# A change to a kernel

A Trainium2 kernel in Tile. Each change is traced through the code before it is run; then its result is given, and at the end why.

## The inputs

From the reference program:

~~~python
D_MODEL = 1024
BATCH = 1
SEQ = 1024
DEPTH = 1
RET_HEADS = 4
RET_DK = 256
RET_DV = 512
RET_CHUNK = 128
RET_QK_W = RET_HEADS * RET_DK
RET_V_W = RET_HEADS * RET_DV
ATT_GROUPS = ((128, 1), (512, 4), (2048, 16))
N_ATT_GROUPS = len(ATT_GROUPS)
ATT_HEADS_PER_GROUP = 4
ATT_HEAD_DIM = 128
ATT_GROUP_W = ATT_HEADS_PER_GROUP * ATT_HEAD_DIM
N_ATT_HEADS = N_ATT_GROUPS * ATT_HEADS_PER_GROUP
REL_BUCKETS = 32
REL_MAX_DIST = 2048
D_FF = 4 * D_MODEL
N_BRANCHES = 2
RMS_EPS = 1e-6
GN_EPS = 1e-5
ROPE_BASE = 10000.0
IN_SIZES = ([RET_QK_W, RET_QK_W, RET_V_W, RET_V_W]
            + [ATT_GROUP_W] * (3 * N_ATT_GROUPS)
            + [D_MODEL] * N_BRANCHES)
IN_COLS = sum(IN_SIZES)
IN_OFFSETS = [sum(IN_SIZES[:i + 1]) for i in range(len(IN_SIZES) - 1)]
kernel_name = "hybrid_retention_dilated_attn_block"
_drawn_inputs = setup_inputs
def setup_inputs(seed: int = 0) -> dict:
    key = jax.random.key(seed)
    ks = jax.random.split(key, 18)
    nrm = jax.random.normal
    f32 = jnp.float32
    return {
        "x": nrm(ks[0], (BATCH, SEQ, D_MODEL), f32),
        "c": nrm(ks[1], (BATCH, D_MODEL), f32),
        "w_ada": nrm(ks[2], (DEPTH, D_MODEL, 6 * D_MODEL), f32) * D_MODEL ** -0.5,
        "b_ada": nrm(ks[3], (DEPTH, 6 * D_MODEL), f32) * 0.02,
        "norm1_g": 1.0 + 0.02 * nrm(ks[4], (DEPTH, D_MODEL), f32),
        "w_in": nrm(ks[5], (DEPTH, D_MODEL, IN_COLS), f32) * D_MODEL ** -0.5,
        "rel_bias": nrm(ks[6], (REL_BUCKETS, N_ATT_HEADS), f32) * 0.5,
        "ret_gn_g": 1.0 + 0.02 * nrm(ks[7], (DEPTH, RET_V_W), f32),
        "ret_gn_b": 0.02 * nrm(ks[8], (DEPTH, RET_V_W), f32),
        "w_ret_out": nrm(ks[9], (DEPTH, RET_V_W, D_MODEL), f32) * RET_V_W ** -0.5,
        "w_att_out": nrm(ks[10], (DEPTH, ATT_GROUP_W, D_MODEL), f32) * ATT_GROUP_W ** -0.5,
        "w_o": nrm(ks[11], (DEPTH, D_MODEL, D_MODEL), f32) * D_MODEL ** -0.5,
        "norm2_g": 1.0 + 0.02 * nrm(ks[12], (DEPTH, D_MODEL), f32),
        "w_ff1": nrm(ks[13], (DEPTH, D_MODEL, D_FF), f32) * D_MODEL ** -0.5,
        "w_ff2": nrm(ks[14], (DEPTH, D_FF, D_MODEL), f32) * D_FF ** -0.5,
        "norm_f_g": 1.0 + 0.02 * nrm(ks[15], (D_MODEL,), f32),
    }
def setup_inputs(seed=0):
    import zlib
    import numpy as np
    out = dict(_drawn_inputs(seed))
    spreads = {}
    factors = {'norm1_g': 5.291,
     'ret_gn_g': 21.418,
     'ret_gn_b': 21.525,
     'norm2_g': 13.749,
     'norm_f_g': 21.063,
     'rel_bias': 14.762}
    for name, (base, spread) in spreads.items():
        noise = np.random.default_rng([zlib.crc32(name.encode()), seed]).standard_normal(out[name].shape)
        drawn = base * np.exp(spread * noise) if base else spread * noise
        out[name] = __import__('jax').numpy.asarray(drawn.astype(out[name].dtype))
    for name, factor in factors.items():
        out[name] = (out[name] * factor).astype(out[name].dtype)
    return out
~~~

## The kernel

This version passes the check below. Parts that the changes do not touch are left out, as marked.

~~~python
import itertools
import math
from contextlib import ExitStack
import numpy as np
import concourse.bass as bass
import concourse.tile as tile
from concourse import mybir
from concourse._compat import with_exitstack
F32 = mybir.dt.float32
F32R = mybir.dt.float32r
AF = mybir.ActivationFunctionType
ALU = mybir.AluOpType
AX = mybir.AxisListType
P = 128
D = 1024
S = 1024
NK = D // P
H = 4
C = 128
NC = S // C
# ... lines 21 to 37 left out
VC_N1 = 0
VC_N2 = 8
VC_NF = 16
VC_BADA = 24
# ... lines 42 to 47 left out
        self.steps = []
        self.marks = []
    def mark(self):
        self.marks.append(sum(len(loads) for loads, _, _ in self.steps))
    def add(self, body, loads=(), manual=False):
        self.steps.append((list(loads), body, manual))
# ... lines 54 to 58 left out
        def issue(hold=None):
            state["hold"] = hold or state["hold"]
            while state["issued"] < min(state["hold"], state["used"] + self.depth):
                i = state["issued"]
                raw = self.pool.tile([P, 1024], F32, tag="raw", name=f"raw{i}")
                src = flat[i][0]
                nc.sync.dma_start(raw if len(src.shape) == 2 else raw.rearrange("p (a b) -> p a b", a=src.shape[1]), src)
                raws[i] = raw
                state["issued"] += 1
# ... lines 68 to 70 left out
        def prepare(s, room, only=False):
            if s >= len(self.steps):
                return
            loads = self.steps[s][0]
            while len(results[s]) < len(loads):
                prep = loads[len(results[s])][1]
                if getattr(prep, "weight", False):
                    if room == 0:
                        return
                    room -= 1
                elif only:
                    return
                if state["used"] not in raws:
                    return
                results[s].append(prep(raws.pop(state["used"])))
                state["used"] += 1
                issue()
        def following(s, mine, steps=2):
# ... lines 89 to 99 left out
        for s, (loads, body, manual) in enumerate(self.steps):
# ... lines 101 to 111 left out
def block_kernel(ctx, tc, io, stop=None, dbg=None):
    nc = tc.nc
    ctx.enter_context(tc.manual_schedule())
    def fv(t):
        return t.bitcast(F32)
    dram = ctx.enter_context(tc.tile_pool(name="dram", bufs=1, space=bass.MemoryType.DRAM))
    cst = ctx.enter_context(tc.tile_pool(name="cst", bufs=1))
    wraw = ctx.enter_context(tc.tile_pool(name="wraw", bufs=3))
    whl = ctx.enter_context(tc.tile_pool(name="whl", bufs=3))
# ... lines 121 to 132 left out
    def ps_s(name, shape=(P, 512)):
        return PS["p"].tile(list(shape), F32, tag="s", bufs=PS["n"], name=name)
    vec = cst.tile([P, VC_W], F32, name="vec")
    ct = cst.tile([P, CS_W], F32, name="ct")
    mods = cst.tile([P, 48], F32, name="mods")
    a1 = cst.tile([P, NK], F32, name="a1")
# ... lines 139 to 145 left out
    ones = ct[:, CS_ONE:CS_ONE + 1]
    mhalf = ct[:, CS_MH:CS_MH + 8]
    SH1, SC1, G1, SH2, SC2, G2 = (8 * i for i in range(6))
    steps = Steps(nc, wraw, 3)
    def split_w(raw):
        hi = whl.tile([P, 1024], F32R, tag="wh", name=raw.name + "h")
        lo = whl.tile([P, 1024], F32R, tag="wl", name=raw.name + "l")
# ... lines 153 to 155 left out
    split_w.weight = True
    def mm3(outs, w, xs, first, last, skip=False):
        wh, wl = w
        for o, (xh, xl) in zip(outs, xs):
            nc.tensor.matmul(o, wl, xh, start=first, stop=False, skip_group_check=skip)
        for o, (xh, xl) in zip(outs, xs):
            nc.tensor.matmul(o, wh, xl, start=False, stop=False, skip_group_check=skip)
        for o, (xh, xl) in zip(outs, xs):
            nc.tensor.matmul(o, wh, xh, start=False, stop=last, skip_group_check=skip)
    def wk(w, k):
        return w[0][:, k * P:(k + 1) * P], w[1][:, k * P:(k + 1) * P]
    ORDER = ("11", "s1", "s3", "s2", "12", "22", "s4")
# ... lines 168 to 175 left out
        def prep(self, *items):
            for q, n in items:
                b11, b12 = self.raw[q, 1][:, :512], self.raw[q, 1][:, 512:]
                b21, b22 = self.raw[q, 2][:, :512], self.raw[q, 2][:, 512:]
                if self.low and self.low[:2] == (q, {"s2": "s1", "s4": "s2"}.get(n)):
                    self.flush()
                if n[0] == "s":
                    if n == "s1":
                        self.s[q] = self.sums(f"{self.name}s{q}")
                    src = self.s[q][:, int(n == "s3")]
                    x, y = {"s1": (b21, b22), "s2": (src, b11), "s3": (b21, b11), "s4": (src, b12)}[n]
                    nc.vector.tensor_add(src, x, y)
                else:
                    src = {"11": b11, "12": b12, "22": b22}[n]
                kind = self.slots.pop(0)
                t = self.place(kind, f"{self.name}w{q}{n}")
                nc.scalar.copy(t[:, :512], src)
                self.flush()
                self.low = q, n, t, src
                self.w[q, n] = t, kind
        def flush(self):
            if self.low:
                _, _, t, src = self.low
                self.low = None
                nc.vector.tensor_sub(t[:, 512:], src, fv(t[:, :512]))
        def mm(self, q, n, ms=range(4)):
# ... lines 202 to 232 left out
        def run(self, items, sums, before=lambda q, n: None, after=lambda q, n: None, ahead=lambda q, n: False,
                rate=lambda q: 9, between=lambda q, n: None):
# ... lines 235 to 251 left out
    right0 = r0.enter_context(tc.tile_pool(name="right0", bufs=1, side="right"))
    cb = right0.tile([P, 1024], F32, name="cb")
    hpool_ctx = ExitStack()
    hpool = hpool_ctx.enter_context(tc.tile_pool(name="hpool", bufs=1))
    hh = [hpool.tile([P, S], F32R, name=f"hh{k}") for k in range(NK)]
    hl = [hpool.tile([P, S], F32R, name=f"hl{k}") for k in range(NK)]
    def halves(h, l):
        return [(h[:, :512], l[:, :512]), (h[:, 512:], l[:, 512:])]
    hx = [halves(hh[k], hl[k]) for k in range(NK)]
    decay = right0.tile([P, H * C], F32, name="decay")
    cs = right0.tile([P, 2, S], F32, name="cossin")
    x_ctx = ExitStack()
# ... lines 264 to 281 stand in the diff
        accs = [acc, *more]
        for i, t in enumerate(accs):
            for b in range(nb):
                nc.tensor.matmul(ss[:, b:b + 1], t[:, b * P:(b + 1) * P], ones, start=i == 0 and (b == 0 or not more),
                                 stop=i + 1 == len(accs), skip_group_check=bool(more))
# ... lines 287 to 289 left out
    def rstd_of(ss, name, pool):
        nb = ss.shape[1]
        rs = pool.tile([P, 8], F32, tag="rs", bufs=2, name=name + "rs")
        nc.vector.tensor_scalar(rs[:, :nb], ss, 1.0 / D, RMS_EPS, op0=ALU.mult, op1=ALU.add)
        nc.gpsimd.tensor_tensor(rs[:, :nb], rs[:, :nb], mhalf[:, :nb], op=ALU.pow)
        return rs
    def rstd_bcast(rs, b0, nb, name):
        rb = ps_s(name + "rb")
        for b in range(nb):
            nc.tensor.matmul(rb[:, b * P:(b + 1) * P], rs[:, b0 + b:b0 + b + 1].to_broadcast([P, P]),
                             ident, start=True, stop=True)
        return rb[:, :nb * P]
    bs1 = xpool.tile([P, NK], F32, name="bs1")
# ... lines 303 to 352 stand in the diff
        r = bias_cut(rows, g)[:12]
        nc.scalar.copy(r, ps)
    def bias_out(g):
        nc.sync.dma_start(brow_d[g], bias_cut(rows, g)[:12])
        for a in range(4):
            src = brow_d[g][4 * g + a:4 * g + a + 1]
            nc.sync.dma_start(bias_d[g][a], src.to_broadcast([P, 384]))
    def mod1(k, parts=(SC1, SH1)):
        for i in parts:
            i += k
            t = early[i]
            nc.vector.scalar_tensor_tensor(t, t, 1.0, cb, op0=ALU.mult, op1=ALU.mult, accum_out=mods[:, i:i + 1])
    def mod_prep(i):
        def prep(raw):
            nc.vector.scalar_tensor_tensor(raw, raw, 1.0, cb, op0=ALU.mult, op1=ALU.mult,
                                           accum_out=mods[:, i:i + 1])
            nc.vector.tensor_add(mods[:, i:i + 1], mods[:, i:i + 1], vec[:, VC_BADA + i:VC_BADA + i + 1])
# ... lines 370 to 389 stand in the diff
            mm3(outs, wk(w, k), hx[k], k == 0, k == NK - 1)
    def proj_gen(ps, w):
        for k in range(NK):
            proj_mm(ps, w, [k])
            yield
    def at(gen, n, call):
        for i, _ in enumerate(gen):
# ... lines 397 to 400 left out
        for _ in gen:
# ... lines 402 to 404 left out
        for i, _ in enumerate(main):
# ... lines 406 to 411 left out
    R = {}
    def open_ret():
        x_ctx.close()
        R["p"] = ret_ctx.enter_context(tc.tile_pool(name="ret", bufs=1, reuse_waits="tile"))
# ... lines 416 to 418 left out
    yt_d = {n: [dram.tile([P, 2, 512], F32, name=f"y{n}{h}") for h in range(H)] for n in ("t1", "t2", "t3", "t4")}
# ... lines 420 to 433 left out
        s1, s2, s3, s4 = (d[f"s{i}"][j] for i in (1, 2, 3, 4))
        def add(out, x):
            nc.gpsimd.dma_start(out, x, accum_op=ALU.add, max_dma_last_dim=8192)
# ... lines 437 to 448 left out
        t1, t2, t3, t4 = (yt_d[n][h] for n in ("t1", "t2", "t3", "t4"))
# ... lines 450 to 471 left out
            t = whl.tile([P, 1024], F32, tag="wl", name="qk01").rearrange("p (a b c) -> p a b c", a=2, b=4)
# ... lines 473 to 480 left out
            v = whl.tile([P, 1024], F32R, tag="wh", name="v00").rearrange("p (a b) -> p a b", a=2)
# ... lines 482 to 486 left out
        src = hd["qk", i]
# ... lines 488 to 492 left out
            t = whl.tile([P, 1024], F32R, tag=("wh", "wl")[i], name=f"j{i}")
# ... lines 494 to 510 left out
        ps = ps_s(f"sT{h}{c}")
# ... lines 512 to 544 left out
        on = hd["o", h, c]
        if c == 0:
            hd["on", h] = [etile(f"on{h}{e}") for e in range(4)]
# ... lines 548 to 562 left out
    def chunk(h, c, ahead, w=None):
# ... lines 564 to 576 left out
        st, sh, sl = R["state"], R["sh"], R["sl"]
# ... lines 578 to 626 left out
        on = p.tile([P, DV], F32, tag="on", bufs=1, name=f"onm{h}{c}")
        nc.vector.tensor_scalar(on, po, ba[:, 0:1], gr, op0=ALU.subtract, op1=ALU.mult)
        hd["o", h, c] = on
        if c % 2 == 1:
            hd["srg", h, c // 2] = etile(f"srg{h}{c // 2}")
            nc.scalar.activation(hd["srg", h, c // 2], flat(hd["rgp"]), AF.Silu)
        if h > 0 and c < 4:
            u_final(h - 1, (c,))
    def wsplit(ap):
        return ap, split_w
# ... lines 637 to 706 stand in the diff
        XA["21", m] = hh[2 * m + 1][:, :512], hl[2 * m + 1][:, :512]
# ... lines 708 to 714 stand in the diff
            e0, e1, o0, o1 = e[:, :512], e[:, 512:], o[:, :512], o[:, 512:]
            sh = mods[:, SH1 + k:SH1 + k + 1]
            if name == "t1":
                r = e0
                nc.vector.tensor_sub(r, e0, e1)
            elif name == "t3":
# ... lines 721 to 762 stand in the diff
    PAIRS = [{"r": r_pairs, "a": a_pairs, "g": g_pairs}[i].pop(0) for i in "rargrargrargrargaa"]
    NA = len(PAIRS)
    OA = {}
    def a_load(q, part):
        pair = PAIRS[q]
        src = io[{"g": "w_gate2", "a": "w_aq"}.get(pair[0]) or f"w_r{pair[1]}"]
        i = 2 * pair[1] + pair[2] if pair[0] == "a" else pair[-1]
        if q == 0 or q % 2 == 0 and part == 2:
            r = x4(f"wa{q}{part}")
        else:
            r = wraw.tile([P, 1024], F32, tag="raw", name=f"wa{q}{part}")
        nc.sync.dma_start(r, src[2 * i + part - 1])
        BA.raw[q, part] = r
    def a_place(kind, name):
        return x4(name, F32R) if kind == "x" else whl.tile([P, 1024], F32R, tag=kind, name=name)
# ... lines 778 to 785 left out
    def a_out(q, n, x, y=None):
# ... lines 787 to 804 left out
        if n in ("12", "21"):
            if pair[0] == "g":
                dst = gate_d[GATES[2 * pair[1] + i]]
            elif pair[0] == "a":
                dst = aq_d[pair[2], pair[1], i]
# ... lines 810 to 812 left out
    def rotate(q):
        _, t, h = PAIRS[q]
# ... lines 815 to 822 left out
                yield
        for i in range(2):
            nc.sync.dma_start(qk_d[h][:, 2 * (t == "k") + i], OA[q][i])
# ... lines 826 to 831 stand in the diff
        def before(q, n):
            if n == ORDER[0] and q + 2 < NA:
                for part in (1, 2):
# ... lines 835 to 842 stand in the diff
                copy_block()
            if turns:
                next(turns[0], None) or None
            if n == ORDER[-1] and PAIRS[q][0] == "r":
                while turns:
                    drain(turns.pop())
                turns.append(rotate(q))
# ... lines 850 to 854 left out
        BA.run([(q, n) for q in range(NA) for n in ORDER], sums, before, after, lambda q, n: n == "s2", lambda q: 1 if q == 0 else 2)
        while turns:
            drain(turns.pop())
        values(ahead)
    VPLAN = {"11": ("11", 1, "a"), "12": ("21", 1, "b"), "s1": ("t1", 1, "c"), "s2": ("t2", -1, "a"),
             "s3": ("t3", -1, "a"), "22": ("t4", -1, "a"), "s4": ("22", 1, "c")}
    VSEQ = [(hp, n) for hp in range(2) for n in VPLAN]
    V = {"post": []}
    def v_place(i, part, j):
        name = f"vw{part}{i}{j}"
        return whl.tile([P, 1024], F32R, tag="w" + part, name=name) if i % 3 == 1 and i < 13 else x4(name, F32R)
# ... lines 866 to 871 left out
        lo, hi, sign = V["w", i, j], v_place(i, "h", j), float(VPLAN[VSEQ[i][1]][1])
        nc.scalar.activation(hi, fv(lo), AF.Copy, scale=sign)
# ... lines 874 to 876 left out
        lo, hi, sign = V.pop(("low", i, j))
# ... lines 878 to 883 left out
        x, _, bank = VPLAN[n]
        new = n in ("11", "12", "s1")
# ... lines 886 to 893 left out
        ps = V["ps", VPLAN[n][2], p]
        if n == "11":
            V["r", p] = x4(f"vr{hp}{p}", F32R)
        r1, r2 = (fv(V["r", p])[:, 512 * j:512 * j + 512] for j in range(2))
# ... lines 898 to 907 left out
            t = wraw.tile([P, 2, DV], F32R, tag="raw", name=f"vo{i}{p}")
# ... lines 909 to 913 left out
            (nc.vector.tensor_sub if n == "s3" else nc.vector.tensor_add)(dst, src, ps)
            nc.scalar.copy(t[:, 0], dst)
            nc.vector.tensor_sub(t[:, 1], dst, fv(t[:, 0]))
        blk = {"12": "11", "s4": "12", "s3": "22", "22": "21"}[n]
        nc.sync.dma_start(v_d[2 * hp + int(blk[0]) - 1][:, p + 4 * (int(blk[1]) - 1)], fv(t))
    def values(ahead):
        last = len(VSEQ) - 1
        for i, (hp, n) in enumerate(VSEQ):
            if i + 2 <= last:
                v_load(i + 2)
            for p in range(4):
# ... lines 925 to 942 left out
                if i == last and p == 0:
                    for m in range(4):
                        nc.gpsimd.dma_start(hh[2 * m][:, 512:], h12_d[m][:, 0])
                        nc.gpsimd.dma_start(hl[2 * m][:, 512:], h12_d[m][:, 1])
        v_post(*V["post"].pop())
        open_ret()
        chunk_tiles()
        for g in (1, 2):
            fetch(g)
        R["state"] = R["p"].tile([P, 2, DV], F32, name="state")
# ... lines 953 to 964 stand in the diff
    for h in range(H):
        for c in range(NC):
            steps.add((lambda h, c: lambda ahead, *w: chunk(h, c, ahead, *w))(h, c),
                      ([wsplit(io["w_rg"][4 * h + c // 2])] if c % 2 == 0 else []) +
                      [mod_load(later_mods[8 * h + i]) for i in ({0: (0, 1), 1: ()}.get(8 * h + c, (c,)))],
                      manual=True)
    A = {}
    att_ctx = ExitStack()
    right_ctx = ExitStack()
    def open_att():
        ret_ctx.close()
        r0.close()
        A["r1"] = right_ctx.enter_context(tc.tile_pool(name="right1", bufs=1, side="right", reuse_waits="tile"))
        A["p"] = att_ctx.enter_context(tc.tile_pool(name="att", bufs=1, reuse_waits="tile"))
# ... lines 979 to 1033 left out
        def prep(raw):
            hi, lo = ring(f"qh{pair}{g}{a}"), ring(f"ql{pair}{g}{a}")
            nc.scalar.mul(hi, raw, QSCALE)
            nc.vector.scalar_tensor_tensor(lo, raw, QSCALE, fv(hi), op0=ALU.mult, op1=ALU.subtract)
            A["q", g, a] = (hi, lo)
        return prep
    def k_split(pair, g, a, ps):
        hi, lo = ring(f"kh{pair}{g}{a}"), ring(f"kl{pair}{g}{a}")
        src, h_, l_ = by_blocks(ps, g), shaped(hi, g), shaped(lo, g)
# ... lines 1043 to 1050 left out
        for bank in SB[g]:
# ... lines 1052 to 1091 left out
        for blk in range(8):
# ... lines 1093 to 1102 left out
        return bass.AP(tensor=t.tensor, offset=t.offset + 512 * o + 256 * pair, ap=ap)
    def v_tile(pair, g, j, n):
        if g == 0:
            return A["r1"].tile([P, S], F32R, tag="att", bufs=8, name=f"{n}{pair}{g}{j}")
# ... lines 1107 to 1111 left out
    def v_split(pair, g, low=True):
# ... lines 1113 to 1120 left out
        hi, lo = A["v", g, j]
# ... lines 1122 to 1134 left out
        return bass.AP(tensor=t.tensor, offset=t.offset, ap=ap)
# ... lines 1136 to 1174 left out
        for blk in range(8):
# ... lines 1176 to 1229 left out
            ah = A["r1"].tile([P, S], F32R, tag="att", bufs=8, name=f"ah{h}")
            al = A["r1"].tile([P, S], F32R, tag="att", bufs=8, name=f"al{h}")
# ... lines 1232 to 1255 left out
    def weave_pv(main, n, pair, *groups):
        parts, waits = sum(4 * len(PT[g]) for g in groups), 2 * len(groups) + 1
        heavy = max(1.0, (parts - waits) / max(1, n - waits))
        total = parts + waits * (heavy - 1)
        done = share = 0
        for wait in pv(pair, *groups):
# ... lines 1262 to 1329 left out
                t = A["r1"].tile([P, S], F32, tag="att", bufs=8, name=f"g0{i}s")
# ... lines 1331 to 1360 left out
        ps = ps_mm("gate9")
# ... lines 1362 to 1382 left out
        sh = mods[:, SH2:SH2 + NK].rearrange("p (m j) -> p m j", j=2)
# ... lines 1384 to 1386 left out
    def k4_mm(ps, w, f, xs, ks=range(4)):
# ... lines 1388 to 1458 left out
        return A["r1"].tile([P, 1024], F32R, tag="att", bufs=8, name=name)
    def r_w(i, s):
        lo, hi = Q["w", i, s], r_place(i, "h", s)
# ... lines 1462 to 1466 left out
        bank = RPLAN[n][2]
        new = n in ("11", "s1", "12") and c == 0
        if new and bank != "c":
            Q["ps", bank, p] = ps_s(f"ro{bank}{p}")
        hi, lo = Q["w", i, p // 2]
# ... lines 1472 to 1475 left out
        ps = Q["ps", RPLAN[n][2], p]
# ... lines 1477 to 1483 left out
        dst = {"11": e[:, :512], "12": e[:, :512], "s2": e[:, 512:], "s4": e[:, 512:]}.get(n)
# ... lines 1485 to 1502 left out
            nc.vector.scalar_tensor_tensor(ga, Q["ps", "a", p], -1.0, ga, op0=ALU.mult, op1=ALU.mult)
# ... lines 1504 to 1512 left out
            t = A["r1"].tile([P, S], F32R, tag="att", bufs=8, name=f"m{i}{hf}")
# ... lines 1514 to 1562 left out
    steps.add(ret_out, manual=True)
    def x1_load(f, src=None):
# ... lines 1565 to 1618 left out
            nc.vector.scalar_tensor_tensor(t, t, a2[:, k:k + 1], G["rb"], op0=ALU.mult, op1=ALU.mult)
# ... lines 1620 to 1640 left out
            t = wraw.tile([P, 1024], F32, tag="raw", name=f"w1r{q}{part}")
# ... lines 1642 to 1941 left out
        def prep(raw):
            hi, lo = b_tiles(f"a{t}")
            nc.scalar.copy(hi, raw)
            nc.vector.tensor_sub(lo, raw, fv(hi))
            M["a", t] = (hi, lo)
        return prep
    def ff2(c, j):
        def body(w):
            xs = [halves(*M["a", 4 * c + k]) for k in range(4)]
            for f in range(2):
                i = 2 * j + f
                ps = [ps_s(f"f2{c}{i}{hf}") for hf in range(2)]
                k4_mm(ps, w, f, xs)
                for hf in range(2):
                    x = G["x1", i][:, 512 * hf:512 * hf + 512]
                    nc.vector.scalar_tensor_tensor(x, ps[hf], mods[:, G2 + i:G2 + i + 1], x, op0=ALU.mult, op1=ALU.add)
# ... lines 1958 to 1961 left out
        def prep(raw):
            for f in range(2):
                src = raw[:, 512 * f:512 * f + 512]
                hi, lo = mh(f"wlh{j}{f}"), mh(f"wll{j}{f}")
                nc.scalar.copy(hi, src)
                nc.vector.tensor_sub(lo, src, fv(hi))
                WL[2 * j + f] = (hi, lo)
# ... lines 1969 to 2056 left out
def _k4(w):
    k = w.shape[0]
    t = w.reshape(k // 512, 4, P, 4, 2, P).transpose(0, 3, 2, 4, 1, 5)
    return np.ascontiguousarray(t).reshape(k // 512 * 4, P, 1024)
def _quads(w):
    k = w.shape[0]
    t = w.reshape(k // 1024, 4, 2, P, 2, 2, 2, P).transpose(0, 6, 2, 4, 3, 5, 1, 7)
    return np.ascontiguousarray(t).reshape(-1, P, 1024)
def _blocks(w):
# ... lines 2066 to 2073 stand in the diff
    t = w.reshape(NK // kk, kk, P, n, width).transpose(3, 0, 2, 1, 4)
    return np.ascontiguousarray(t).reshape(n * (NK // kk), P, 1024)
def _vec(v):
    return np.asarray(v).reshape(-1, P).T
def _constants():
    f = np.float32
# ... lines 2080 to 2082 left out
    cossin = np.stack([np.cos(ang), np.sin(ang)], axis=1).astype(f)
    cst = np.zeros((P, CS_W), f)
    decay = np.zeros((P, H * C), f)
# ... lines 2086 to 2110 left out
def pack(x, c, w_ada, b_ada, norm1_g, w_in, rel_bias, ret_gn_g, ret_gn_b,
         w_ret_out, w_att_out, w_o, norm2_g, w_ff1, w_ff2, norm_f_g):
    A = np.asarray
    w = A(w_in)[0]
    att = w[:, 6144:10752].reshape(1024, 3, 3, 512)
    gates = lambda js: np.concatenate([w[:, 10752 + P * j:10752 + P * j + P] for j in js], axis=1)
    a = {
# ... lines 2118 to 2124 left out
        "rel_bias": A(rel_bias),
        "w_rq": _pairs(w[:, 0:1024]),
        "w_rk": _pairs(w[:, 1024:2048]),
        "w_rv": _vblocks(w[:, 2048:4096]),
# ... lines 2129 to 2135 stand in the diff
        "w_att_out": _k4(A(w_att_out)[0]),
        "w_o": _cols(A(w_o)[0]),
        "w_ff1": _pairs(A(w_ff1)[0]),
        "w_ff2": _k4(A(w_ff2)[0, 3072:]),
# ... lines 2140 to 2143 left out
def kernel(**inputs):
# ... lines 2145 to 2148 left out
    arrays, io = {}, {}
    for name, a in packed.items():
        arrays[f"in_{name}_dram"] = a
        io[name] = nc.dram_tensor(f"in_{name}_dram", a.shape, mybir.dt.from_np(a.dtype), kind="ExternalInput").ap()
    io["out"] = nc.dram_tensor("out_0_dram", (NK, P, S), F32, kind="ExternalOutput").ap()
# ... lines 2154 to 2158 left out
~~~

## The check

Each version is built for the chip and then run in the instruction-level simulator with its race detector on. The run must end, and the outputs must be finite and agree with the reference within bounds. A version can fail by a data race, a semaphore race, a deadlock, NaN or inf, wrong values, a read of memory that it has not written, or a refusal by the build. The simulator fills memory that was never written with NaN and refuses most reads of bytes that still belong to an earlier tile. Tile gives a tile its slot at its first write; tiles of one tag take their slots in the order in which the code first writes them, while other ready work may be reordered; a deadlock over slots is found when the kernel is built.

## Change 1, to the kernel above

~~~diff
--- before.py
+++ after.py
@@ -264,18 +264,15 @@
     xpool = x_ctx.enter_context(tc.tile_pool(name="xpool", bufs=1, reuse_waits="tile"))
     def x4(name, dt=F32):
         return xpool.tile([P, 1024], dt, tag="x", bufs=26, name=name)
-    xt = [x4(f"xt{k}") for k in range(NK)]
-    rb1 = x4("rb1")
+    xt, rb1 = [], []
     onehot = [x4("onehot0"), x4("onehot1")]
     rows = [x4("rows"), onehot[1][:, 384:]]
     brow_d = [dram.tile([12, 384], F32, name=f"browd{g}") for g in range(3)]
     bias_d = [[dram.tile([P, 384], F32, name=f"biasd{g}_{a}") for a in range(4)] for g in range(3)]
     early = {}
-    def early_load(k):
-        for i in (SC1 + k, SH1 + k):
-            early[i] = x4(f"em{i}")
-            nc.sync.dma_start(early[i], io["w_ada"][i])
-        nc.sync.dma_start(xt[k], io["xT"][k])
+    def ada_load(i):
+        early[i] = x4(f"em{i}")
+        nc.sync.dma_start(early[i], io["w_ada"][i])
     def rstd_rows(acc, name, pool, meanwhile=None, more=()):
         nb = acc.shape[1] // P
         ss = ps_s(name + "ss")
@@ -303,50 +300,40 @@
     rel = xpool.tile([P, 12], F32, name="rel")
     dsh1 = xpool.tile([P, NK // 2], F32, name="dsh1")
     ss1 = xpool.tile([P, NK], F32, name="ss1")
+    rsn = xpool.tile([P, NC], F32, name="rsn")
     first = {"lows": []}
+    rs_d = dram.tile([1, S], F32, name="rsd")
     def bias_cut(t, g):
         return t[0][:, 384 * g:384 * g + 384] if g < 2 else t[1][:, :384]
     def startup(issue, prepare, limits):
         limits = iter(limits)
         first["release"] = lambda: issue(next(limits))
-        crow, orow = x4("crow")[:1], x4("orow")[:1, :P]
-        nc.vector.memset(rel[32:33], 1.0)
-        nc.vector.memset(orow, 1.0)
-        nc.sync.dma_start(crow, io["c"])
-        xn = [x4(f"xn{b}") for b in range(NC)]
-        for b in range(NC):
-            nc.sync.dma_start(xn[b], io["x"][b])
-            if b == 1:
-                nc.sync.dma_start(rel[:32], io["rel_bias"])
-                for g in range(3):
-                    nc.sync.dma_start(bias_cut(onehot, g)[:33], io["onehot"][:, 384 * g:384 * g + 384])
-            if b == 4:
-                nc.sync.dma_start(ct, io["cst"])
-                nc.sync.dma_start(vec, io["vec"])
-        for k in range(NK):
-            early_load(k)
-            if k in (0, 1, 3):
-                issue((k + 3) // 2)
-        for j in range(2):
-            pc = ps_s(f"pc{j}")
-            nc.tensor.matmul(pc, orow, crow[:, j * 512:(j + 1) * 512], start=True, stop=True)
-            nc.scalar.activation(cb[:, j * 512:(j + 1) * 512], pc, AF.Silu)
-        for b in range(NC):
-            nc.scalar.activation(xn[b], xn[b], AF.Square, accum_out=ss1[:, b:b + 1])
-        for g in range(3):
-            bias_rows(g)
-        rs = rstd_of(ss1, "n1", xpool)
-        mod1(0)
-        nc.vector.tensor_scalar_add(bs1, vec[:, VC_BADA + SC1:VC_BADA + SC1 + NK], 1.0)
-        h1_mods(0)
-        first["rb"] = [rstd_bcast(rs, 4 * j, 4, f"n1{j}") for j in range(2)]
-        prepare(1)
-        for j in range(2):
-            h1_scale(0, j)
-        mod1(1, (SC1,))
-        h1_low(0)
-        first["lows"].pop(0)()
-        mod1(1, (SH1,))
+    def late_low(f=None):
+        if first["lows"]:
+            first["lows"].pop()()
+        if f:
+            first["lows"].append(f)
+    def plain_split(k, ts):
+        nc.scalar.mul(hh[k][:, ts], xt[k][:, ts], a1[:, k:k + 1])
+    def plain_low(k):
+        nc.vector.scalar_tensor_tensor(hl[k], xt[k], a1[:, k:k + 1], fv(hh[k]), op0=ALU.mult, op1=ALU.subtract)
+    def scale_mod(k):
+        mod1(k, (SC1,))
+        nc.vector.scalar_tensor_tensor(a1[:, k:k + 1], mods[:, SC1 + k:SC1 + k + 1], bs1[:, k:k + 1],
+                                       vec[:, VC_N1 + k:VC_N1 + k + 1], op0=ALU.add, op1=ALU.mult)
+    def shift_mod(k):
+        mod1(k, (SH1,))
+        sh = mods[:, SH1 + k:SH1 + k + 1]
+        nc.vector.tensor_add(sh, sh, vec[:, VC_BADA + SH1 + k:VC_BADA + SH1 + k + 1])
+    def h_scale(k, j):
+        t = xt[k][:, 512 * j:512 * j + 512]
+        nc.vector.scalar_tensor_tensor(t, t, a1[:, k:k + 1], rb1[0][:, 512 * j:512 * j + 512],
+                                       op0=ALU.mult, op1=ALU.mult)
+    def h_split(k, j):
+        ts, sh = slice(512 * j, 512 * j + 512), mods[:, SH1 + k:SH1 + k + 1]
+        t, hi, lo = xt[k][:, ts], hh[k][:, ts], hl[k][:, ts]
+        nc.scalar.activation(hi, t, AF.Identity, bias=sh)
+        late_low(lambda: nc.vector.scalar_tensor_tensor(lo, t, sh, fv(hi), op0=ALU.add, op1=ALU.subtract))
     def bias_rows(g):
         ps = ps_s(f"pb{g}")[:12, :384]
         nc.tensor.matmul(ps, rel[:33], bias_cut(onehot, g)[:33], start=True, stop=True)
@@ -370,20 +357,6 @@
         return prep
     def mod_load(i):
         return io["w_ada"][i], mod_prep(i)
-    def h1_mods(k):
-        sh = mods[:, SH1 + k:SH1 + k + 1]
-        nc.vector.tensor_add(sh, sh, vec[:, VC_BADA + SH1 + k:VC_BADA + SH1 + k + 1])
-        nc.vector.scalar_tensor_tensor(a1[:, k:k + 1], mods[:, SC1 + k:SC1 + k + 1], bs1[:, k:k + 1],
-                                       vec[:, VC_N1 + k:VC_N1 + k + 1], op0=ALU.add, op1=ALU.mult)
-    def h1_scale(k, j=None):
-        ts = slice(0, S) if j is None else slice(512 * j, 512 * j + 512)
-        t = xt[k][:, ts]
-        nc.vector.scalar_tensor_tensor(t, t, a1[:, k:k + 1], rb1 if j is None else first["rb"][j],
-                                       op0=ALU.mult, op1=ALU.mult)
-        nc.scalar.activation(hh[k][:, ts], t, AF.Identity, bias=mods[:, SH1 + k:SH1 + k + 1])
-    def h1_low(k):
-        nc.vector.scalar_tensor_tensor(hl[k], xt[k], mods[:, SH1 + k:SH1 + k + 1], fv(hh[k]),
-                                       op0=ALU.add, op1=ALU.subtract)
     def proj_mm(ps, w, ks=range(NK)):
         outs = ps if isinstance(ps, list) else [ps[:, 0, :], ps[:, 1, :]]
         for k in ks:
@@ -637,70 +610,287 @@
     va_d = [dram.tile([S, 512], F32, name=f"vad{g}") for g in range(3)]
     aq_d = {(p, g, a): dram.tile([P, S], F32, name=f"aqd{p}{g}{a}") for p in range(2) for g in range(3) for a in range(2)}
     h12_d = [dram.tile([P, 2, 512], F32, name=f"h12d{m}") for m in range(4)]
-    av = {}
-    def av_k(g, k, w):
-        ws = slice((k % 2) * 512, (k % 2) * 512 + 512)
-        if k == 0:
-            av[g] = [ps_s(f"av{g}{c}") for c in range(NC)]
-        if g == 0:
-            parts = ((hh, 0), (hl, 0), (hh, 1)) if k == 0 else ((hh, 1), (hh, 0), (hl, 0))
-            groups = (parts[:1], parts[1:2], parts[2:]) if k == 0 else (parts[:2], parts[2:])
-        else:
-            parts = ((hh, 1), (hh, 0), (hl, 0))
-            groups = (parts,)
-        for group in groups:
-            for c in range(NC):
-                for x, j in group:
-                    nc.tensor.matmul(av[g][c], x[k][:, c * C:(c + 1) * C], w[j][:, ws], start=k == 0 and (x, j) == parts[0],
-                                     stop=k == NK - 1 and (x, j) == parts[2], skip_group_check=True)
-        for c in range(NC) if k == NK - 1 else ():
+    xn, wa = [], []
+    def x_load(k):
+        xt.append(x4(f"xt{k}"))
+        nc.sync.dma_start(xt[k], io["xT"][k])
+    def xn_load(b):
+        xn.append(x4(f"xn{b}"))
+        nc.sync.dma_start(xn[b], io["x"].rearrange("c p d -> (c p) d").rearrange("(p b) d -> b p d", b=NC)[b])
+    def xn_square(b):
+        nc.scalar.activation(xn[b], xn[b], AF.Square, accum_out=ss1[:, b:b + 1])
+    def wa_load(kk, parts=(slice(0, 1024),)):
+        if len(wa) == kk:
+            wa.append([x4(f"wv{kk}"), None, None])
+        for cs_ in parts:
+            nc.sync.dma_start(wa[kk][0][:, cs_], io["w_av"][kk][:, cs_])
+    def wa_split(kk, parts=(slice(0, 1024),)):
+        if wa[kk][1] is None:
+            wa[kk][1:] = [whl.tile([P, 1024], F32R, tag=t, name=f"wv{kk}{t}") for t in ("wh", "wl")]
+        raw, hi, lo = wa[kk]
+        for cs_ in parts:
+            nc.scalar.copy(hi[:, cs_], raw[:, cs_])
+            if kk > 0:
+                nc.gpsimd.tensor_sub(lo[:, cs_], raw[:, cs_], fv(hi[:, cs_]))
+    def first_values(ahead):
+        H0, H1 = slice(0, 512), slice(512, 1024)
+        nc.sync.dma_start(cb, io["c"].to_broadcast([P, D]))
+        nc.scalar.dma_start(rel[:32], io["rel_bias"])
+        for g in range(3):
+            nc.scalar.dma_start(bias_cut(onehot, g)[:33], io["onehot"][:, 384 * g:384 * g + 384])
+        nc.scalar.dma_start(vec, io["vec"])
+        nc.gpsimd.dma_start(ct, io["cst"])
+        nc.vector.memset(rel[32:33], 1.0)
+        loads = []
+        for k in range(NK):
+            loads += [(ada_load, SC1 + k), (x_load, k)]
+            if k == 0:
+                loads.append((wa_load, 0, (H0, H1)))
+            if k in (2, 4, 6):
+                loads.append((wa_load, k // 2))
+            loads += [(xn_load, b) for b in {3: (0, 1, 2, 3), 4: (4, 5), 5: (6, 7)}.get(k, ())]
+        loads += [(ada_load, SH1 + k) for k in (0, 2, 4, 6)] + [(u_load, 0)]
+        loads += [(ada_load, SH1 + k) for k in (1, 3, 5, 7)]
+        def more(n):
+            for f, *args in [loads.pop(0) for _ in loads[:n]]:
+                f(*args)
+        more(17)
+        nc.scalar.activation(cb, cb, AF.Silu)
+        wa_split(0, (H0,))
+        nc.vector.tensor_scalar_add(bs1, vec[:, VC_BADA + SC1:VC_BADA + SC1 + NK], 1.0)
+        for g in range(3):
+            bias_rows(g)
+        scale_mod(0)
+        plain_split(0, H0)
+        plain_split(0, H1)
+        wa_split(0, (H1,))
+        wh, wl = (fv(t) for t in wa[0][1:])
+        plain_low(0)
+        nc.vector.tensor_sub(wa[0][2][:, H0], wa[0][0][:, H0], wh[:, H0])
+        av = [ps_s(f"av{c}") for c in range(NC)]
+        def mms(k, parts, cs_=range(NC)):
+            w, ws = wa[k // 2][1:], slice((k % 2) * 512, (k % 2) * 512 + 512)
+            for c in cs_:
+                for x, j in parts:
+                    nc.tensor.matmul(av[c], x[k][:, c * C:(c + 1) * C], w[j][:, ws], start=k == 0 and (x, j) == (hh, 0),
+                                     stop=k == NK - 1 and (x, j) == (hl, 0), skip_group_check=True)
+        for k in range(NK):
+            more((2, 3, 4, 5, 6, 9, 0, 0)[k])
+            if k + 1 < NK:
+                scale_mod(k + 1)
+                for ts in (H0, H1):
+                    plain_split(k + 1, ts)
+                if k % 2 == 1:
+                    wa_split((k + 1) // 2)
+                plain_low(k + 1)
+                if k == 0:
+                    nc.vector.tensor_sub(wa[0][2][:, H1], wa[0][0][:, H1], wh[:, H1])
+            for b in {2: (0, 1), 3: (2, 3), 4: (4, 5), 5: (6, 7)}.get(k, ()):
+                xn_square(b)
+            if k == 5:
+                rs = rstd_of(ss1, "n1", xpool)
+                rb1.append(x4("rb1"))
+                nc.sync.dma_start(rs_d.rearrange("o (p b) -> (o p) b", b=NC), rs)
+                nc.sync.dma_start(rb1[0], rs_d.to_broadcast([P, S]))
+                nc.sync.dma_start(rsn, bass.AP(tensor=rs_d.tensor, offset=rs_d.offset, ap=[[1, P], [P, NC]]))
+            if k == 6:
+                for m in range(4):
+                    shift_mod(2 * m)
+            if k == 0:
+                mms(k, [(hh, 0)])
+                mms(k, [(hl, 0)])
+                mms(k, [(hh, 1)])
+            elif k < NK - 1:
+                mms(k, [(hh, 1), (hh, 0)])
+                mms(k, [(hl, 0)])
+            if k == 6:
+                for m in range(4):
+                    h_scale(2 * m, 0)
+                    h_split(2 * m, 0)
+                u_w(0, 0, "pool")
+                u_w(0, 1, "pool")
+                late_low()
+        for c in range(NC):
+            mms(NK - 1, [(hh, 1), (hh, 0), (hl, 0)], [c])
             if c % 2 == 0:
-                t = x4(f"avo{g}{c}")
+                t = x4(f"avo{c}")
             o = t[:, DV * (c % 2):DV * (c % 2) + DV]
-            nc.scalar.copy(o, av[g][c])
-            nc.sync.dma_start(va_d[g][c * C:(c + 1) * C], o)
-    def split_first(raw):
-        hi = whl.tile([P, 1024], F32R, tag="wh", name=raw.name + "h")
-        lo = whl.tile([P, 1024], F32R, tag="wl", name=raw.name + "l")
-        nc.scalar.copy(hi, raw)
-        first["lows"].append(lambda: nc.vector.tensor_sub(lo, raw, fv(hi)))
-        return hi, lo
-    split_first.weight = True
-    def av_first(kk):
-        def body(ahead, w):
-            for k in (2 * kk, 2 * kk + 1):
-                if k == 0:
-                    for j, rb in enumerate(first["rb"]):
-                        nc.scalar.copy(rb1[:, 512 * j:512 * j + 512], rb)
-                if k % 2 == 0:
-                    ahead(1)
-                if k + 1 < NK:
-                    h1_mods(k + 1)
-                    h1_scale(k + 1)
-                    if first["lows"]:
-                        first["lows"].pop(0)()
-                        h1_low(k + 1)
-                        if k + 2 < NK:
-                            mod1(k + 2)
-                    elif k + 2 < NK:
-                        mod1(k + 2, (SC1,))
-                        h1_low(k + 1)
-                        mod1(k + 2, (SH1,))
-                    else:
-                        h1_low(k + 1)
-                av_k(0, k, w)
-                if k == 3:
-                    first["release"]()
-                if k == 4:
-                    for g in range(3):
-                        bias_out(g)
-                if k == NK - 1:
-                    ahead(1)
-                    if first["lows"]:
-                        first["lows"].pop(0)()
-                    nc.sync.dma_start(cs, io["cossin"])
-                    nc.sync.dma_start(decay, io["decay"])
-        return body
+            nc.scalar.mul(o, av[c], rsn[:, c:c + 1])
+            nc.sync.dma_start(va_d[0][c * C:(c + 1) * C], o)
+    UPLAN = {"11": ("11", 1, "a"), "12": ("21", 1, "b"), "s1": ("t1", 1, "c"), "s2": ("t2", -1, "a"),
+             "s4": ("22", 1, "c"), "s3": ("t3", -1, "a"), "22": ("t4", -1, "a")}
+    USEQ = list(UPLAN)
+    U = {}
+    def u_place(i, part, j):
+        name = f"uw{part}{i}{j}"
+        return whl.tile([P, 1024], F32R, tag="w" + part, name=name) if i % 2 == 0 else x4(name, F32R)
+    def u_raw(dst, blk, j):
+        nc.sync.dma_start(dst, io["w_av2"][("11", "12", "21", "22").index(blk), j])
+    def u_load(i):
+        n = USEQ[i]
+        for j in range(2):
+            if n in ("s1", "s3"):
+                U["sum", j] = x4(f"usum{i}{j}")
+                u_raw(U["sum", j], "21", j)
+        for j in range(2):
+            if i == 0:
+                U["more", i, j] = x4(f"uraw{j}")
+            else:
+                U["more", i, j] = whl.tile([P, 1024], F32, tag=("wh", "wl")[j], name=f"um{i}{j}")
+            u_raw(U["more", i, j], {"s1": "22", "s2": "11", "s4": "12", "s3": "11"}.get(n, n), j)
+    def u_sum(i):
+        for j in range(2):
+            s = U["sum", j]
+            nc.gpsimd.tensor_add(s, s, U["more", i, j])
+    def u_w(i, j, low="dve"):
+        n = USEQ[i]
+        sign = float(UPLAN[n][1])
+        src = U["sum", j] if n[0] == "s" else U["more", i, j]
+        hi, lo = u_place(i, "h", j), u_place(i, "l", j)
+        nc.scalar.activation(hi, src, AF.Copy, scale=sign)
+        U["w", i, j] = hi, lo
+        if low == "pool":
+            nc.gpsimd.tensor_sub(lo, src, fv(hi))
+        elif sign > 0:
+            late_low(lambda: nc.vector.tensor_sub(lo, src, fv(hi)))
+        else:
+            late_low(lambda: nc.vector.scalar_tensor_tensor(lo, src, -1.0, fv(hi), op0=ALU.mult, op1=ALU.subtract))
+    def u_mm(i, p, ms=range(4)):
+        n = USEQ[i]
+        x, _, bank = UPLAN[n]
+        new = n in ("11", "12", "s1")
+        if new and ms[0] == 0:
+            U["ps", bank, p] = ps_s(f"u{bank}{p}")
+        for m in ms:
+            xh, xl = (t[:, p * P:p * P + P] for t in XA[x, m])
+            wh, wl = (t[:, 512 * (m % 2):512 * (m % 2) + 512] for t in U["w", i, m // 2])
+            mm3([U["ps", bank, p]], (xh, xl), [(wh, wl)], new and m == 0, m == 3, True)
+    def u_post(i, p):
+        n = USEQ[i]
+        ps = U["ps", UPLAN[n][2], p]
+        if n == "11":
+            U["r", p] = wraw.tile([P, 1024], F32, tag="raw", name=f"ur{p}") if p < 3 else x4(f"ur{p}")
+        r1, r2 = (U["r", p][:, 512 * j:512 * j + 512] for j in range(2))
+        if n in ("11", "s2"):
+            nc.scalar.copy(r1, ps)
+            return
+        if n == "s1":
+            nc.scalar.mul(r2, ps, -1.0)
+            return
+        if n == "22":
+            nc.scalar.mul(r1, ps, -1.0)
+        elif n == "s3":
+            nc.vector.tensor_sub(r2, r2, ps)
+        else:
+            nc.vector.tensor_add(r1, r1, ps)
+        blk = {"12": "11", "s4": "12", "s3": "22", "22": "21"}[n]
+        c = p + 4 * (int(blk[1]) - 1)
+        nc.sync.dma_start(va_d[int(blk[0])][c * C:(c + 1) * C], r2 if n == "s3" else r1)
+    def shift_rows(k):
+        t = wa[k // 2][0][:, 512 * (k % 2):512 * (k % 2) + 512]
+        nc.gpsimd.tensor_scalar_mul(t, t, mods[:, SH1 + k:SH1 + k + 1])
+    def shift_sum(kk):
+        nc.gpsimd.tensor_add(wa[0][0], wa[0][0], wa[kk][0])
+    def shift_out():
+        ps = ps_s("shw")
+        for j in range(2):
+            nc.tensor.matmul(ps, ones.to_broadcast([P, P]), wa[0][0][:, 512 * j:512 * j + 512], start=j == 0, stop=j == 1)
+        t = x4("shw")
+        for j in range(2):
+            nc.scalar.copy(t[:, 512 * j:512 * j + 512], ps)
+        for i in range(4):
+            dst = va_d[0][2 * C * i:2 * C * (i + 1)].rearrange("(a p) x -> p a x", p=P)
+            nc.gpsimd.dma_start(dst, t.rearrange("p (a x) -> p a x", a=2), accum_op=ALU.add)
+    def more_values(ahead):
+        last = len(USEQ) - 1
+        post = []
+        for i, n in enumerate(USEQ):
+            if i == 0:
+                u_load(1)
+            if n == "11":
+                for m in range(4):
+                    u_mm(0, 0, [m])
+                    u_mm(0, 1, [m])
+                    u_mm(0, 2, [m])
+                    u_mm(0, 3, [m])
+                    for k in range(2 * m + 1, 2 * m + 2):
+                        shift_mod(k)
+                        h_scale(k, 0)
+                        h_split(k, 0)
+                        shift_rows(k - 1)
+                u_w(1, 0)
+                u_w(1, 1)
+                late_low()
+                u_load(2)
+                for p in range(4):
+                    u_post(0, p)
+                sh = mods[:, SH1:SH1 + NK].rearrange("p (m j) -> p m j", j=2)
+                nc.vector.tensor_sub(dsh1, sh[:, :, 0], sh[:, :, 1])
+                for m in range(4):
+                    h_scale(2 * m, 1)
+                u_sum(2)
+                for k in (1, 3, 5, 7):
+                    shift_rows(k)
+                for kk in (1, 2, 3):
+                    shift_sum(kk)
+                for g in range(3):
+                    bias_out(g)
+                continue
+            for p in range(4):
+                u_mm(i, p)
+                if post:
+                    u_post(*post.pop())
+                post.append((i, p))
+                if p == 0 and n[0] != "2" and USEQ[i + 1][0] == "s" and i > 1:
+                    u_sum(i + 1)
+                if p == 1 and i + 2 <= last:
+                    u_load(i + 2)
+                if n == "12":
+                    sums_of_h("t1", [p])
+                    if p > 1:
+                        u_w(2, p - 2)
+                    if p == 3:
+                        late_low()
+                        for m in range(4):
+                            h_scale(2 * m + 1, 1)
+                elif n == "s1":
+                    sums_of_h("t2", [p])
+                    if p > 1:
+                        u_w(3, p - 2)
+                    if p == 3:
+                        late_low()
+                elif n == "s2":
+                    h_split(2 * p + 1, 1)
+                    if p > 1:
+                        u_w(4, p - 2)
+                    h_split(2 * p, 1)
+                    if p == 3:
+                        late_low()
+                        for m in range(4):
+                            nc.sync.dma_start(h12_d[m][:, 0], fv(hh[2 * m][:, 512:]))
+                            nc.sync.dma_start(h12_d[m][:, 1], fv(hl[2 * m][:, 512:]))
+                elif n == "s4":
+                    sums_of_h("t3", [p])
+                    if p > 1:
+                        u_w(5, p - 2)
+                    if p == 3:
+                        late_low()
+                        nc.sync.dma_start(cs, io["cossin"])
+                        nc.sync.dma_start(decay, io["decay"])
+                        a_load(0, 1)
+                        a_load(0, 2)
+                elif n == "s3":
+                    sums_of_h("t4", [p])
+                    if p > 1:
+                        u_w(6, p - 2)
+                    if p == 3:
+                        late_low()
+                        shift_out()
+                elif n == "22":
+                    BA.prep((0, ORDER[p]))
+                    if p == 3:
+                        BA.flush()
+        u_post(*post.pop())
     XA = {}
     for m in range(4):
         XA["11", m] = hh[2 * m][:, :512], hl[2 * m][:, :512]
@@ -708,7 +898,6 @@
         XA["22", m] = hh[2 * m + 1][:, 512:], hl[2 * m + 1][:, 512:]
         XA["t4", m] = hh[2 * m][:, 512:], hl[2 * m][:, 512:]
     def sums_of_h(name, ms=range(4)):
-        low = None
         for m in ms:
             k = 2 * m + 1
             e, o = xt[2 * m], xt[k]
@@ -721,42 +910,17 @@
                 r = e1
                 nc.vector.scalar_tensor_tensor(r, e1, dsh1[:, m:m + 1], o1, op0=ALU.add, op1=ALU.subtract)
             elif name == "t2":
-                r = o1
+                r = e0
                 nc.vector.scalar_tensor_tensor(r, o1, sh, e0, op0=ALU.add, op1=ALU.add)
             else:
                 r = o0
-                nc.vector.scalar_tensor_tensor(r, o0, sh, o1, op0=ALU.add, op1=ALU.subtract)
+                nc.vector.scalar_tensor_tensor(r, o0, sh, e0, op0=ALU.add, op1=ALU.subtract)
             if name != "t4":
                 t = x4(f"xa{name}{m}", F32R)
                 XA[name, m] = t[:, :512], t[:, 512:]
-            if low:
-                nc.vector.tensor_sub(low[0], low[1], fv(low[2]))
             hi, lo = XA[name, m]
             nc.scalar.copy(hi, r)
-            low = lo, r, hi
-        nc.vector.tensor_sub(low[0], low[1], fv(low[2]))
-    def av_step(g, kk):
-        def body(w):
-            if (g, kk) == (1, 0):
-                for m in range(4):
-                    nc.sync.dma_start(h12_d[m][:, 0], fv(hh[2 * m][:, 512:]))
-                    nc.sync.dma_start(h12_d[m][:, 1], fv(hl[2 * m][:, 512:]))
-                sh = mods[:, SH1:SH1 + NK].rearrange("p (m j) -> p m j", j=2)
-                nc.vector.tensor_sub(dsh1, sh[:, :, 0], sh[:, :, 1])
-            for k in (2 * kk, 2 * kk + 1):
-                av_k(g, k, w)
-            if g == 1 and kk < 3:
-                sums_of_h(("t1", "t3", "t2")[kk])
-            if (g, kk) == (1, 3):
-                a_load(0, 1)
-                a_load(0, 2)
-            if (g, kk) == (2, 1):
-                BA.prep((0, "11"), (0, "s1"))
-            if (g, kk) == (2, 2):
-                a_load(1, 1)
-                a_load(1, 2)
-                BA.prep((0, "s3"), (0, "s2"))
-        return body
+            late_low(lambda lo=lo, r=r, hi=hi: nc.vector.tensor_sub(lo, r, fv(hi)))
     r_pairs = [("r", t, h) for h in range(H) for t in "qk"]
     a_pairs = [("a", g, p) for p in range(2) for g in range(3)]
     g_pairs = [("g", i) for i in range(len(GATES) // 2)]
@@ -826,6 +990,8 @@
     gate_d = [dram.tile([P, S], F32, name=f"gated{i}") for i in range(16)]
     BA = Blocks("qa", XA, ["x"] * 4 + ["wh", "wl"] * 3, lambda kind: True, a_place, a_two, a_temps, a_out)
     def queries_keys(ahead):
+        a_load(1, 1)
+        a_load(1, 2)
         for _ in range(4):
             copy_block()
         sums = [(q, n) for q in range(NA) for n in ORDER][4:]
@@ -835,8 +1001,6 @@
                     a_load(q + 2, part)
         turns = []
         def after(q, n):
-            if q == 0 and n in ("11", "s1"):
-                sums_of_h("t4", (0, 1) if n == "11" else (2, 3))
             if q == 0 and n == "22":
                 gn_signs()
             if n in ("s1", "s2", "12"):
@@ -953,12 +1117,8 @@
         R["sh"] = R["p"].tile([P, 2, DV], F32R, name="stateh")
         R["sl"] = R["p"].tile([P, 2, DV], F32R, name="statel")
         banks(False)
-    for kk in range(4):
-        steps.add(av_first(kk), [(io["w_av"][kk], split_first)], manual=True)
-    for g in (1, 2):
-        for kk in range(4):
-            steps.add(av_step(g, kk), [(io["w_av"][4 * g + kk], split_first if (g, kk) == (1, 0) else split_w)])
-    steps.mark()
+    steps.add(first_values, manual=True)
+    steps.add(more_values, manual=True)
     steps.add(queries_keys, manual=True)
     later_mods = [G1 + k for k in range(NK)] + [SH2 + k for k in range(NK)] + \
                  [SC2 + k for k in range(NK)] + [G2 + k for k in range(NK)]
@@ -2066,8 +2226,8 @@
     t = _quads(w).reshape(2, 4, 2, P, 1024).transpose(1, 3, 0, 2, 4)
     return np.ascontiguousarray(t.reshape(4, P, 4, 1024).transpose(0, 2, 1, 3))
 def _vblocks(w):
-    t = w.reshape(4, 2, P, 2, 2, 512).transpose(4, 1, 2, 3, 0, 5)
-    return np.ascontiguousarray(t.reshape(4, P, 4, 1024).transpose(0, 2, 1, 3))
+    t = w.reshape(4, 2, P, -1, 2, 512).transpose(4, 1, 2, 3, 0, 5)
+    return np.ascontiguousarray(t.reshape(4, P, -1, 1024).transpose(0, 2, 1, 3))
 def _vcols(w, width):
     n = w.shape[1] // width
     kk = 1024 // width
@@ -2129,7 +2289,8 @@
         "w_rg": _cols(w[:, 4096:6144]),
         "w_aq": _pairs(att[:, :, 0].reshape(1024, 1536)),
         "w_ak": _cols(att[:, :, 1].reshape(1024, 1536)),
-        "w_av": _vcols(att[:, :, 2].reshape(1024, 1536), 512),
+        "w_av": _vcols(att[:, 0, 2], 512),
+        "w_av2": _vblocks(att[:, 1:, 2].reshape(1024, 1024)),
         "w_gate": _cols(gates(i for c in COVER for i in c)),
         "w_gate2": _pairs(gates(GATES)),
         "w_ret_out": _blocks(A(w_ret_out)[0]),
~~~

### Trace

1. Hunks in the diff's order.
 - Hunk 1: `xt` and `rb1` become lists filled later. `ada_load` replaces `early_load` (tag "x", 26 slots).
 - Hunk 2: adds `rsn` and the DRAM tile `rs_d`. `startup` keeps only `limits = iter(limits)` and the `release` line. New helpers are `late_low`, `plain_split`, `plain_low`, `scale_mod`, `shift_mod`, `h_scale` and `h_split`.
 - Hunk 3: `h1_mods`, `h1_scale` and `h1_low` go.
 - Hunk 4: `av_*` is replaced by `first_values` (group 0) and by the `u_*` functions with `more_values` (groups 1 and 2, in seven block products). Tags touched are x, wh, wl, raw, s and, through `rstd_of`, rs.
 - Hunks 5 and 6: `sums_of_h` puts t2 in `e0`, reads `e0` in t4, and defers its lows. `av_step` goes.
 - Hunks 7 and 8: `a_load(1, ..)` moves into `queries_keys`, and the t4 sums leave `after`.
 - Hunk 9: two manual steps replace twelve, and `steps.mark()` goes.
 - Hunks 10 and 11: `_vblocks` is generalised, `w_av` shrinks, and `w_av2` is new.

2. Row statistics. `xn[b][p]` is token 8p+b, so `rs[p, b]` belongs to token 8p+b, and the write `"o (p b) -> (o p) b"` puts it at `rs_d[8p+b]`. `rsn` uses `[[1, P], [P, NC]]`, so `rsn[p, c]` is `rs_d[p + 128c]`, which is the row order of `av[c]`. `rb1[0]` is the same row broadcast. `mhalf` lies in `ct`, which is loaded first. The indices agree.

3. Does the "x" tag run out? The load list has 37 entries, and the counts taken are 17, 2, 3, 4, 5, 6.
 - Before trip k=2 the writes are 2 onehot, 1 rows and 22 loads, 25 in all. Freed are onehot0 and SC0 to SC2, leaving 21. Four more make 25.
 - Trip 2 frees SC3, xn0 and xn1, leaving 22. Trip 3 asks for five, a total of 27. The last (SH4) waits for `scale_mod(4)` of the same trip, whose tile is already loaded. That vector work depends on nothing behind the waiting DMA.
 - After trip 3 there are 24. Trip 4 adds SH6, two `uraw` and four odd SH, and trip 5 adds `rb1`: 32. SC5, xn4, xn5, SC6, xn6 and xn7 go by then: 26, exactly full.
 - Trip 6 frees SC7, four even SH and, with `u_w(0, 0..1)`, two `uraw`: 19. No cycle.

4. Do wh and wl (3 slots each) close? At trip 6 `wv3` is live and `u_w(0, 0..1)` adds two: 3. `u_load(1)` adds one per tag after `wv3`'s last matmul. Later each step has two `uw` tiles of even i plus one `um` tile; for example at i=3, `um5` plus `uw4` twice is 3, with `um4` freed by `u_sum(4)`. It closes.

5. PSUM: `av` takes eight tiles. "11" takes four for bank a, "12" four for b, and "s1" four for c once b's are posted, one trip late. "s2" accumulates on into bank a after `u_post(0, p)` has copied it. `shw` comes after c is released. Taking PS["n"] as 8, which the passing code's eight `av` tiles need, this closes.

6. Are the deferred lows and in-place sums sound? t1 writes `e0 = e0 - e1`, and its pending low is emptied by `late_low()` at p==3 of "12", before t2 writes `e0`. t2 = o1 + sh + e0, and t3 = e1 + dsh1 - o1 still finds `o1` intact. `h_split(2 * p, 1)` reads e1 in "s2", before t3 in "s4" overwrites it. t4 = o0 + sh - t2 reads `e0`, where t2 now is. The `h12_d` stores precede t4's writes into `hh[2m][:, 512:]`. Sound.

7. The group-0 shift. `shift_rows` multiplies each weight row by its own shift, `shift_sum` folds the tiles, and `shift_out` sums partitions and both halves with `start=j == 0`, `stop=j == 1`. The wh/wl splits of those rows were finished earlier. The accumulate is issued from GpSimd; the Trainium skill's DMA page gives accumulate to that queue. It closes.

8. Weight sums for the block products: which tile does each `u_w` read? `USEQ` is 0 "11", 1 "12", 2 "s1", 3 "s2", 4 "s4", 5 "s3", 6 "22".
 - `u_load(2)` sets `U["sum", j]` to `usum2j` holding block 21, with `um2` holding 22. `u_sum(2)` makes s1, read by `u_w(2, j)` at i=1, p=2 and 3. Correct.
 - i=2, p=0: `u_sum(3)` adds 11, giving s2. `u_w(3, j)` at p=2, 3 reads it. Between them, p=1 calls `u_load(4)`; "s4" is not in `("s1", "s3")`, so the name is not rebound. Correct.
 - i=3, p=0: `u_sum(4)` adds block 12 in `usum2j`, giving s4.
 - i=3, p=1: `if p == 1 and i + 2 <= last: u_load(i + 2)` calls `u_load(5)`. `USEQ[5]` is "s3", so `U["sum", j] = x4(f"usum{i}{j}")` rebinds both names to `usum50` and `usum51`, and `u_raw(U["sum", j], "21", j)` fills them with block 21.
 - i=3, p=2 and 3: `u_w(4, p - 2)` evaluates `src = U["sum", j] if n[0] == "s" else U["more", i, j]` at the call. This is now `usum5j`.

9. Could something save the old name? `u_w` keeps no earlier reference, `U["w", 4, j]` is written only here, and the deferred low captures the same new `src`. So hi and lo both represent raw block 21, consistent with each other but not s4. The tile was written by the DMA, so no unwritten or stale bytes are read, and ordinary tracking orders the read against the DMA and against `u_sum(5)` at i=4, p=0. No race and no refusal.

10. Where does it go? `u_mm(4, p)` multiplies `XA["22"]` by these weights into bank c, on top of s1's product. `u_post(4, p)` adds that to r1 and stores `blk` "12": `va_d[1]`, chunks 4 to 7. Half the tokens of attention group 1 get values from block 21 in place of s1 + 11 + 12. The entries are finite and of ordinary size, so the difference is of the order of the values themselves.

11. Later places. `u_sum(5)` at i=4 uses the rebound tile as intended, so s3 is right. Who calls `first["release"]` and what `limits` holds without the mark is in lines left out, so no finding is drawn there.

12. Weighing. Slots and banks close by the counts above. The certain fault, on every schedule, is the rebinding of `U["sum", j]` by `u_load(5)` at i=3, p=1, ahead of `u_w(4, j)` at p=2 and 3. The forecast is a run that ends with finite outputs that differ from the reference.

Verdict before the run: it gives wrong values (chance of passing: 4 in 100).

### Result

The version deadlocked.

~~~text
DeadlockException: Deadlock detected!
Tile uwl51_1171 (needed by I-1174, InstTensorScalarPtr from kernel.py::757) is waiting for a slot of tag 'x' of pool 'xpool' (bufs=26); all of that tag's slots are held by ur3_788, usum51_1029, uwh50_1148, uwh51_1170, uwl50_1149, wv0_281, xat10_833, xat11_855, xat12_874, xat13_897, xat20_927, xat21_948, xat22_966, xat23_988, xat30_1106, xat31_1127, xat32_1145, xat33_1167, xt0_279, xt1_286, xt2_290, xt3_296, xt4_308, xt5_377, xt6_418, xt7_455.
If the tiles on a line above must be live at the same time, raise bufs= for their tag or give some of them another tag.
  line 2315, in kernel: with tile.TileContext(nc) as tc:
~~~

## Trying a fix

The message stops at `uwl51`, the low half from `u_w(5, 1)`. In "s4" at p == 3 the 26 slots hold eight `xt`, twelve `xat`, `ur3`, `wv0`, `usum51`, `uwh50`, `uwl50` and `uwh51`. `uwl51` is the 27th. Its subtraction must precede `usum51`'s release, and the t4 sums that release `xt` follow it on the vector queue. `wv0` waits for `shift_out()`, placed in "s3", although its sum is ready in "11". A repair must supply one slot. Calling `shift_out()` after `shift_sum` frees `wv0` while four PSUM banks are still open for "12", without more SBUF. Separately, `u_load(5)` rebinds `U["sum", j]` before `u_w(4, j)` reads it, as step 8 found. The sum tiles therefore get separate keys for the two chains, i up to 4 and i = 5.

~~~diff
--- before.py
+++ after.py
@@ -731,6 +731,6 @@
         for j in range(2):
             if n in ("s1", "s3"):
-                U["sum", j] = x4(f"usum{i}{j}")
-                u_raw(U["sum", j], "21", j)
+                U["sum", i > 4, j] = x4(f"usum{i}{j}")
+                u_raw(U["sum", i > 4, j], "21", j)
         for j in range(2):
             if i == 0:
@@ -741,10 +741,10 @@
     def u_sum(i):
         for j in range(2):
-            s = U["sum", j]
+            s = U["sum", i > 4, j]
             nc.gpsimd.tensor_add(s, s, U["more", i, j])
     def u_w(i, j, low="dve"):
         n = USEQ[i]
         sign = float(UPLAN[n][1])
-        src = U["sum", j] if n[0] == "s" else U["more", i, j]
+        src = U["sum", i > 4, j] if n[0] == "s" else U["more", i, j]
         hi, lo = u_place(i, "h", j), u_place(i, "l", j)
         nc.scalar.activation(hi, src, AF.Copy, scale=sign)
@@ -834,4 +834,5 @@
                 for kk in (1, 2, 3):
                     shift_sum(kk)
+                shift_out()
                 for g in range(3):
                     bias_out(g)
@@ -886,5 +887,4 @@
                     if p == 3:
                         late_low()
-                        shift_out()
                 elif n == "22":
                     BA.prep((0, ORDER[p]))
~~~

Without `wv0` the count at `uwl51` is exactly 26. In "s2" both pairs of sum tiles live beside `uw3`, for 25. The following `a_load(0, ..)` pair can wait, since t4 needs no new x slot and releases `xt`. The early `shw` takes a fifth PSUM bank beside bank a and is copied out without waiting for "12". The main risks are a later tile shortage in left-out lines of `queries_keys` and a numerical fault that the deadlock hid. Chance of passing: 72 in 100.

The patched version passed the check.

The pass confirms that with `shift_out()` called in "11" the slots of tag `x` suffice and the values agree; the patched version was not run on a chip. The patch cures the shortage. In code order the `shw` matmuls now stand ahead of "12", and they need GpSimd's `shift_rows` and `shift_sum` first. The patch changes the separate sum keys together with it, so its pass proves neither part alone.

## Why change 1 failed

The check's rules decide the case: Tile gives a slot at the first write, and tiles of one tag are first written in code order. Under `tc.manual_schedule()`, which fixes each engine's order here, a slot whose release stands behind the waiting write in one queue cannot help that write.

Before the change this order was harmless. The split weights of groups 1 and 2 lay in tags `wh` and `wl`, and neither their raw tiles nor any sums of them were kept in `x`.

The second fault has its own rule: a dictionary entry is looked up when `u_w` runs, so a key filled again by a later load yields the later tile. Tile orders the accesses to that tile and cannot know that another was meant.

On a chip. The build stops while the instructions are being ordered, so no program exists and nothing reaches a chip.

The trace in hindsight. Step 3 closed tag `x` with "No cycle" after `first_values` and never counted it in `more_values`. Step 4 counted only wh and wl there, although `u_place` sends every odd i to `x4`. Step 6 even noted that t4 reads `e0`, but weighed it for values only, not for how long it keeps the even `xt` alive. Step 7 followed `shift_out` for its arithmetic and its queue, not for how long it keeps `wv0`.

Step 11 skipped slots in the later trips, and step 12's "Slots and banks close by the counts above" went beyond those counts. Its forecast of a run that ends was therefore false.

Steps 8 to 10 found a second fault, the rebinding by `u_load(5)` before `u_w(4, j)`. The code supports it, but the build stopped first, so its wrong values were never run. The patched version does not have it, because it keys the sums by `i > 4`.

To carry over. When a change adds several kinds of tile to one nearly full tag, count that tag at every later trip, including deferred first writes and the source each still holds, and follow every old tile to its last read.
